# A change to a kernel

A Trainium2 kernel in raw Bass. Each change is traced through the code before it is run; then its result is given, and at the end why.

## The inputs

From the reference program:

~~~python
D_MODEL = 1024
BATCH = 1
SEQ = 256
DEPTH = 2
DEC_BATCH = 8
DEC_SEQ = 16
PAST_LEN = 128
CHUNK = 64
N_META = 16
MIX_WIDTH = D_MODEL
ATTN_WIDTH = MIX_WIDTH // 2
POOL_WIDTH = MIX_WIDTH - ATTN_WIDTH
HEAD_DIM = 64
N_HEADS = ATTN_WIDTH // (2 * HEAD_DIM)
POOL_WINDOWS = (2, 4, 8, 16)
N_POOL_GROUPS = len(POOL_WINDOWS)
POOL_GROUP_WIDTH = POOL_WIDTH // N_POOL_GROUPS
POOL_STATE = max(POOL_WINDOWS) - 1
IN_COLS = 3 * ATTN_WIDTH + POOL_WIDTH
N_EXPERTS = 16
N_EXPERT_GROUPS = 4
EXPERTS_PER_GROUP = N_EXPERTS // N_EXPERT_GROUPS
TOP_K = 2
D_EXPERT = D_MODEL // 2
Q_BLOCK = 128
ALPHA = (2 * DEPTH) ** 0.25
BETA = (8 * DEPTH) ** -0.25
LN_EPS = 1e-5
kernel_name = 'hybrid_stream_diffattn_pool_grouped_moe'
_drawn_inputs = setup_inputs
def setup_inputs(seed: int = 0) -> dict:
    key = jax.random.key(seed)
    ks = jax.random.split(key, 24)
    f32 = jnp.float32
    def nrm(k, shape, scale):
        return jax.random.normal(k, shape, f32) * scale
    v_col_scale = jnp.ones((IN_COLS,), f32).at[2 * ATTN_WIDTH:3 * ATTN_WIDTH].set(BETA)
    return {
        'x_prompt': nrm(ks[0], (BATCH, SEQ, D_MODEL), 1.0),
        'x_sample': nrm(ks[1], (DEC_BATCH, DEC_SEQ, D_MODEL), 1.0),
        'cache_k': nrm(ks[2], (DEPTH, DEC_BATCH, PAST_LEN, N_HEADS, 2 * HEAD_DIM), 1.0),
        'cache_v': nrm(ks[3], (DEPTH, DEC_BATCH, PAST_LEN, N_HEADS, 2 * HEAD_DIM), BETA),
        'state_pool': nrm(ks[4], (DEPTH, DEC_BATCH, POOL_STATE, POOL_WIDTH), 1.0),
        'meta_tokens': nrm(ks[5], (N_META, D_MODEL), 1.0),
        'ln_in_g': 1.0 + nrm(ks[6], (D_MODEL,), 0.05),
        'ln_in_b': nrm(ks[7], (D_MODEL,), 0.02),
        'w_in': nrm(ks[8], (DEPTH, D_MODEL, IN_COLS), D_MODEL ** -0.5) * v_col_scale,
        'lambda_qk': nrm(ks[9], (DEPTH, 4, HEAD_DIM), 0.1),
        'subln_w': 1.0 + nrm(ks[10], (DEPTH, 2 * HEAD_DIM), 0.05),
        'w_pool': nrm(ks[11], (DEPTH, N_POOL_GROUPS, POOL_GROUP_WIDTH, POOL_GROUP_WIDTH), POOL_GROUP_WIDTH ** -0.5),
        'pool_scale': 1.0 + nrm(ks[12], (DEPTH, POOL_WIDTH), 0.1),
        'w_out': nrm(ks[13], (DEPTH, MIX_WIDTH, D_MODEL), MIX_WIDTH ** -0.5 * BETA),
        'ln1_g': 1.0 + nrm(ks[14], (DEPTH, D_MODEL), 0.05),
        'ln1_b': nrm(ks[15], (DEPTH, D_MODEL), 0.02),
        'router_w': nrm(ks[16], (D_MODEL, N_EXPERTS), D_MODEL ** -0.5),
        'router_b': nrm(ks[17], (N_EXPERTS,), 0.01),
        'w_gate': nrm(ks[18], (DEPTH, N_EXPERTS, D_MODEL, D_EXPERT), D_MODEL ** -0.5),
        'w_up': nrm(ks[19], (DEPTH, N_EXPERTS, D_MODEL, D_EXPERT), D_MODEL ** -0.5),
        'w_down': nrm(ks[20], (DEPTH, N_EXPERTS, D_EXPERT, D_MODEL), D_EXPERT ** -0.5 * BETA),
        'ln2_g': 1.0 + nrm(ks[21], (DEPTH, D_MODEL), 0.05),
        'ln2_b': nrm(ks[22], (DEPTH, D_MODEL), 0.02),
    }
def setup_inputs(seed=0):
    import zlib
    import numpy as np
    out = dict(_drawn_inputs(seed))
    spreads = {}
    factors = {}
    for name, (base, spread) in spreads.items():
        noise = np.random.default_rng([zlib.crc32(name.encode()), seed]).standard_normal(out[name].shape)
        drawn = base * np.exp(spread * noise) if base else spread * noise
        out[name] = __import__('jax').numpy.asarray(drawn.astype(out[name].dtype))
    for name, factor in factors.items():
        out[name] = (out[name] * factor).astype(out[name].dtype)
    return out
~~~

## The kernel

This version passes the check below. Parts that the changes do not touch are left out, as marked.

~~~python
from contextlib import ExitStack
import numpy as np
import concourse.bass as bass
from concourse import mybir
F32 = mybir.dt.float32
F32R = mybir.dt.float32r
I32 = mybir.dt.int32
U32 = mybir.dt.uint32
ALU = mybir.AluOpType
ACT = mybir.ActivationFunctionType
X = mybir.AxisListType.X
DEPTH, D, NMETA, SEQ, DB, DS, PAST = 2, 1024, 16, 256, 8, 16, 128
P = 128
KT = D // P
HEADS, HD = 4, 64
AW = HEADS * 2 * HD
NTOK = NMETA + SEQ + DB * DS
TC = [16, 144, 272, 0]
TN = [128, 128, 128, 16]
# ... lines 20 to 22 left out
ALPHA = float((2 * DEPTH) ** 0.25)
# ... lines 24 to 36 left out
C_ID, C_LN, C_HALF, C_EARLY = 0, 128, 128 + 16 * NORMS, 130 + 16 * NORMS
# ... lines 38 to 41 left out
C_SUB, C_SCALE, C_RW, C_RB, C_END = (C_POOL + n for n in (64, 66, 74, 202, 218))
# ... lines 43 to 63 left out
    for col, first, n in ((C_D1, 128, 272), (C_D0, 0, 144)):
# ... lines 65 to 84 left out
def tiles_of(l):
    return range(4) if l + 1 < DEPTH else range(3)
# ... lines 87 to 90 left out
Q_, K_, V_, U_ = range(4)
# ... lines 92 to 124 left out
def program(nc, t, o):
    ctx = ExitStack()
    with ctx:
# ... lines 128 to 134 left out
        def sem(name):
            return ctx.enter_context(nc.semaphore(name))
        PS = ctx.enter_context(nc.psum_tensor("PS", [P, 8, 512], F32))
        ring = sb("ring", [P, SLOTS, CH])
        H = sb("H", [P, 4, D])
        FT = sb("FT", [P, KT, NTOK])
        QK = sb("QK", [P, 2 * HEADS * NTOK])
        CT = sb("CT", [P, C_END - 0])
        M = sb("M", [P, 7216])
        N = sb("N", [P, 5608])
# ... lines 145 to 147 left out
        cols = sb("cols", [P, DEPTH])
        lam = sb("lam", [P, 8])
        stats = sb("stats", [P, 4, 16])
        gates = sb("gates", [P, 4, 2])
# ... lines 152 to 162 left out
        V = M[:, 4416:6464].rearrange("p (t n) -> p t n", t=4)
# ... lines 164 to 189 left out
        rcp, best, first, pick, psum, total = (N[:, 150 + 2 * i:152 + 2 * i] for i in range(6))
        many = N[:, 162:166]
        where8 = sb("where8", [P, 8], U32)
        rw = CT[:, C_RW:C_RW + KT * NE].rearrange("p (k e) -> p k e", k=KT)
# ... lines 194 to 202 left out
        yb = [a.rearrange("p (k n) -> p k n", k=2) for a in (M[:, 0:2048], M[:, 2048:4096], QK[:, 0:2048],
                                                             N[:, 2816:4864])]
        gb = M[:, 4160:6208].rearrange("p (k n) -> p k n", k=2)
        lq = N[:, 2048:2560].rearrange("p (l n) -> p l n", l=DEPTH)
# ... lines 207 to 210 left out
        us = nc.dram_tensor("us", (DEPTH, DB, DS, AW), F32, kind="Internal").ap()
        landed = [sem(f"slot_landed{s}") for s in range(SLOTS)]
        x_in = [sem(f"x_in{j}") for j in range(4)]
        early_in, consts_in, lq_in, gb_in = sem("early_in"), sem("consts_in"), sem("lq_in"), sem("gb_in")
        ck_in, cv_in = sem("ck_in"), sem("cv_in")
        state_in, wpool_in = sem("state_in"), sem("wpool_in")
        lam_sum, lam_exp, lam_done, qz_zero = sem("lam_sum"), sem("lam_exp"), sem("lam_done"), sem("qz_zero")
        dve_step, pool_step, act_step = sem("dve_step"), sem("pool_step"), sem("act_step")
        ln_var, ln_rstd, z_done, h_done = sem("ln_var"), sem("ln_rstd"), sem("z_done"), sem("h_done")
        hx_ps, hx_dve, hx_act = sem("hx_ps"), sem("hx_dve"), sem("hx_act")
        proj_ps, proj_sb, qz_done = sem("proj_ps"), sem("proj_sb"), sem("qz_done")
        task_ps, task_act, task_dve = sem("task_ps"), sem("task_act"), sem("task_dve")
        score_ps, score_max, exp_done, w_done = sem("score_ps"), sem("score_max"), sem("exp_done"), sem("w_done")
        av_ps, sq_done, rs_done, o_scaled, mix_done = (
            sem("av_ps"), sem("sq_done"), sem("rs_done"), sem("o_scaled"), sem("mix_done"))
        cv_used = sem("cv_used")
        d4_done = sem("d4_done")
        k_out, v_out, u_out, us_out = sem("k_out"), sem("v_out"), sem("u_out"), sem("us_out")
        op_ps, res_done = sem("op_ps"), sem("res_done")
        xs_out = sem("xs_out")
        lg_ps, lg_max, ex_done, mask_done, rank_ps, rank_read = (
            sem("lg_ps"), sem("lg_max"), sem("ex_done"), sem("mask_done"), sem("rank_ps"), sem("rank_read"))
        hot_done, total_ps, idx_in, idx_ps, idx_ready, routed = (
            sem("hot_done"), sem("total_ps"), sem("idx_in"), sem("idx_ps"), sem("idx_ready"), sem("routed"))
        xg_in = [sem(f"xg_in{i}") for i in range(2)]
        xg_zero = sem("xg_zero")
        xt_ps, xt_hi, xt_lo = sem("xt_ps"), sem("xt_hi"), sem("xt_lo")
        up_hi, up_lo, up_used = sem("up_hi"), sem("up_lo"), sem("up_used")
        down_hi, down_lo, down_used = sem("down_hi"), sem("down_lo"), sem("down_used")
        silu_done, hid_done = sem("silu_done"), sem("hid_done")
# ... lines 241 to 247 stand in the diff
        rank_moved = sem("rank_moved")
        pool_past_wait = sem("pool_past_wait")
        block = ctx.enter_context(nc.Block())
        def dense_use(l, rb):
            return l + PAIRS * rb
        def round_use(l, rb, r):
# ... lines 254 to 256 left out
            return ring[:, s, j * SUB:(j + 1) * SUB], w_lo[:, c:c + SUB]
        def z_of(q):
            return Z1 if q in LN1 else Z2
        def order(q):
            return tuple(tiles_of((q - 1) // 2)) if q else (0, 1, 2, 3)
        def ln_count(q, n):
# ... lines 263 to 268 stand in the diff
                n = view.shape[-1]
                sp.dma_start(ring[:, s, :].rearrange("p (k n) -> p k n", n=n), view).then_inc(landed[s], 16)
            def expert(w, l, e):
                return w[l, bass.ds(e, 1), :, :].rearrange("o (k p) n -> p (o k) n", p=P)
            def load_up(l, e, s, E, dense):
                for n, (w, was) in enumerate((("w_gate", dense[0]), ("w_up", dense[1]))):
                    if was is None:
                        sp.wait_ge(up_used, 8 * E - 12 + 4 * n)
                    else:
                        sp.wait_ge(*was)
                    load(s + n, expert(t[w], l, e))
            def load_down(l, e, s, E, was):
                if was is None:
                    sp.wait_ge(down_used, 4 * E - 4)
                else:
                    sp.wait_ge(*was)
                load(s, expert(t["w_down"], l, e))
            def round_(l, E0, first_round):
                d = [(proj_ps, 16 * l + 1 + max(POS[4 * h + c] for c in range(4))) for h in range(HEADS)]
                d += [(op_ps, 4 * l + len(tiles_of(l))), (op_ps, 4 * l + len(tiles_of(l)))]
# ... lines 289 to 297 left out
                with sp.Fori(2, PAIRS) as i:
# ... lines 299 to 305 left out
            sp.dma_start(H[:, 0, :], t["x_prompt"][0, 0:P, :]).then_inc(x_in[0], 16)
            sp.dma_start(H[:, 1, :], t["x_prompt"][0, P:2 * P, :]).then_inc(x_in[1], 16)
            sp.dma_start(H[:, 2, :], t["x_sample"].rearrange("b t n -> (b t) n")).then_inc(x_in[2], 16)
            sp.dma_start(H[0:NMETA, 3, :], t["meta_tokens"]).then_inc(x_in[3], 16)
            for l in range(DEPTH):
# ... lines 311 to 313 left out
                for s in (0, 1, 3, 4, 5, 2) if l > 0 else range(SLOTS):
                    w, c = ("w_in", s) if s < 4 else ("w_out", s - 4)
                    if l > 0 and s == 3:
                        for j in range(4):
                            sp.wait_ge(y_in[j], 16 * l)
                    if l > 0:
                        sp.wait_ge(*last[s])
                    load(s, t[w][l, :, c * 512:(c + 1) * 512].rearrange("(k p) n -> p k n", p=P))
                    if l == 0 and s == 0:
                        for k, row in ((0, t["ln_in_g"]), (1, t["ln_in_b"])):
                            sp.dma_start(gb[:, k, :], row.partition_broadcast(P)).then_inc(gb_in, 16)
                        sp.dma_start(lq.rearrange("p l n -> p (l n)"),
                                     t["lambda_qk"].rearrange("l i d -> (l i d)").partition_broadcast(P)
                                     ).then_inc(lq_in, 16)
                        sp.dma_start(CT[:, C_EARLY:C_END], t["table"][:, C_EARLY:C_END]).then_inc(consts_in, 16)
                round_(l, 16 * rb, True)
                sp.wait_ge(routed, l + 1)
                more = sp.value_load(more_rounds[0:1, 0:1], min_val=0, max_val=3)
                R = more + 1
                with sp.If(more > 0):
# ... lines 334 to 339 stand in the diff
                pe.wait_ge(landed[s], 16 * (use + 1))
            def turn_z(q, n):
                j = order(q)[n]
                pe.wait_ge(z_done, ln_count(q, n))
                if 4 * q + n >= 2:
                    pe.wait_ge(hx_dve, 4 * q + n - 1)
                    pe.wait_ge(hx_act, 4 * q + n - 1)
                z = z_of(q)[n % 2]
                for half in range(2):
                    bank = 2 + half if q in LN1 else 2 + 2 * (n % 2) + half
                    if q in LN1 and n >= 1:
                        pe.wait_ge(hx_dve, 4 * q + n)
                        pe.wait_ge(hx_act, 4 * q + n)
                    for k in range(4):
                        mm = pe.transpose(PS[:, bank, k * P:k * P + TN[j]],
                                          z[0:TN[j], (4 * half + k) * P:(4 * half + k + 1) * P],
                                          ident[0:TN[j], 0:TN[j]])
                    mm.then_inc(hx_ps, 1)
            def logits(l, n):
                j, q = order(LN1[l])[n], LN1[l]
                pe.wait_ge(hx_dve, 4 * q + n + 1)
                pe.wait_ge(hx_act, 4 * q + n + 1)
                if n >= 2:
                    pe.wait_ge(rank_read, 4 * l + n - 1)
                if n >= 1:
                    pe.wait_ge(ex_done, 4 * l + n)
                for k in range(KT):
                    mm = pe.matmul(PS[0:TN[j], 4, 0:NE], FT[:, k, TC[j]:TC[j] + TN[j]], rw[:, k, :], start=(k == 0),
                                   stop=(k == KT - 1))
                mm.then_inc(lg_ps, 1)
            def rank(l, n):
                tiles = order(LN1[l])
                j = tiles[n]
                pe.wait_ge(ex_done, 4 * l + n + 1)
                pe.wait_ge(mask_done, 4 * l + n)
                for m in range(n):
                    i = tiles[m]
                    pe.matmul(PS[0:TN[j], 4, 64:64 + NE], ones[0:TN[i], 0:TN[j]], mask[0:TN[i], i, :], start=(m == 0),
                              stop=False)
                pe.wait_ge(mask_done, 4 * l + n + 1)
                pe.matmul(PS[0:TN[j], 4, 64:64 + NE], tri[0:TN[j], 0:TN[j]], mask[0:TN[j], j, :], start=(n == 0),
                          stop=True).then_inc(rank_ps, 1)
            def totals(l):
                tiles = order(LN1[l])
                pe.wait_ge(res_done, 4 * l + len(tiles))
                for n, j in enumerate(tiles):
                    mm = pe.matmul(PS[:, 6 * (len(tiles) % 2), 0:NE], ones[0:TN[j], :], mask[0:TN[j], j, :],
                                   start=(n == 0), stop=(n == len(tiles) - 1))
                mm.then_inc(total_ps, 1)
            def index_part(l, n, bank):
                tiles = order(LN1[l])
                j = tiles[n]
                for k in range(2):
                    mm = pe.matmul(PS[:, bank, 0:2 * NE], hot[k][0:TN[j], j, :], vals[0:TN[j], j, k, :],
                                   start=(n == 0 and k == 0), stop=(n == len(tiles) - 1 and k == 1))
# ... lines 395 to 400 left out
            def proj(l, m, use):
# ... lines 402 to 405 left out
                w = ring[:, h, :].rearrange("p (k n) -> p k n", k=KT)
                for k in range(KT):
                    mm = pe.matmul(PS[:, n % 2, 0:NTOK], w[:, k, c * P:(c + 1) * P], FT[:, k, :],
                                   start=(k == 0), stop=(k == KT - 1))
# ... lines 410 to 425 left out
            def rows_turned(l, kind, h):
# ... lines 427 to 429 left out
                for y, x in enumerate((1, 2) if kind == "u" else range(4)):
                    mm = pe.transpose(PS[0:TN[x], bank, y * P:(y + 1) * P], src[:, TC[x]:TC[x] + TN[x]], ident)
# ... lines 432 to 438 left out
            def scores(l, i):
# ... lines 440 to 446 left out
                for m in range(2):
                    r = slice(64 * m, 64 * m + 64)
                    if kind in ("frames1", "frames0"):
                        q0, n = (TC[1], 272) if kind == "frames1" else (TC[0], 144)
# ... lines 451 to 478 left out
            def av(l, i):
# ... lines 480 to 493 left out
                else:
# ... lines 495 to 501 left out
                    pe.sem_inc(cv_used, 1)
# ... lines 503 to 576 left out
            def out_proj(l, use):
                tiles = order(LN1[l])
# ... lines 579 to 610 left out
            def moe_round(l, rb, r):
# ... lines 612 to 650 left out
                def down(i, par, first):
# ... lines 652 to 654 left out
                    if not first:
                        pe.wait_ge(o_sb, E)
                    for j in range(4):
# ... lines 658 to 660 left out
                        for h in (h_hi, h_lo):
                            for half in range(2):
                                pe.matmul(PS[:, 5 + half, :], h[:, c], w_hi[j][:, half * 512:(half + 1) * 512],
                                          start=(j == 0 and h is h_hi), stop=False)
                        pe.wait_ge(down_lo, 4 * E + j + 1)
                        for half in range(2):
                            mm = pe.matmul(PS[:, 5 + half, :], h_hi[:, c], lo[:, half * 512:(half + 1) * 512],
                                           start=False, stop=(j == 3))
                        mm.then_inc(down_used, 1)
                def pair(i, first, last):
                    up(i, 0, first)
                    turn_x(i, 1)
                    if not first:
                        down(i - 1, 1, False)
                    turn_hid(i, 0, first)
# ... lines 676 to 678 left out
                    down(i, 0, first)
# ... lines 680 to 690 left out
            for l in range(DEPTH):
                if l > 0:
                    for n in range(4):
                        turn_z(LN2[l - 1], n)
                for j in range(4):
                    pe.wait_ge(hx_dve, 4 * LN2[l - 1] + j + 1 if l else j + 1)
                    pe.wait_ge(hx_act, 4 * LN2[l - 1] + j + 1 if l else j + 1)
# ... lines 698 to 701 left out
                moe_round(l, rb, 0)
# ... lines 703 to 705 left out
                with pe.If(more > 0):
                    with pe.Fori(1, R) as r:
                        pe.wait_ge(idx_in, rb + r - l)
                        for n in range(len(order(LN1[l]))):
                            mm = index_part(l, n, 7)
                        mm.then_inc(idx_ps, 1)
                        moe_round(l, rb, r)
                rb = rb + R
        @block.vector
        def _(dve):
            steps = [0]
            def did(ins):
                steps[0] += 1
                ins.then_inc(dve_step, 1)
                return steps[0]
            def after(n):
                dve.wait_ge(dve_step, n)
            def then(ins):
                after(did(ins))
            def ln_front(q, j):
                n = TN[j]
                st = stats[0:n, j, :]
                for half in range(2):
                    c = did(dve.bn_stats(st[:, 6 * half:6 * half + 6], H[0:n, j, half * 512:(half + 1) * 512]))
                after(c)
                then(dve.bn_aggr(st[:, 12:14], st[:, 0:12]))
                dve.tensor_scalar(st[:, 14:15], st[:, 13:14], EPS, None, ALU.add).then_inc(ln_var, 1)
            def ln_z(q, n):
                j = order(q)[n]
                rows = TN[j]
                st = stats[0:rows, j, :]
                dve.wait_ge(ln_rstd, ln_count(q, n))
                if 4 * q + n >= 2:
                    dve.wait_ge(hx_ps, 8 * q + 2 * n - 2)
                dve.tensor_scalar(z_of(q)[n % 2][0:rows], H[0:rows, j, :], st[:, 12:13], st[:, 15:16], ALU.subtract,
                                  ALU.mult).then_inc(z_done, 1)
            def ln_h_gain(q, n):
                j = order(q)[n]
                h = H[0:TN[j], j, :]
                if n == 0:
                    dve.wait_ge(gb_in, 32 * (q + 1))
                if q == LN2[-1]:
                    dve.wait_ge(ln_rstd, ln_count(q, n))
                then(dve.scalar_tensor_tensor(h, h, stats[0:TN[j], j, 12:13], gb[0:TN[j], 0, :], ALU.subtract,
                                              ALU.mult))
            def ln_h_shift(q, n):
                j = order(q)[n]
                h = H[0:TN[j], j, :]
                dve.scalar_tensor_tensor(h, h, stats[0:TN[j], j, 15:16], gb[0:TN[j], 1, :], ALU.mult, ALU.add
                                         ).then_inc(h_done, 1)
            def turned_h(q, n):
                j = order(q)[n]
                bank = 2 if q in LN1 else 2 + 2 * (n % 2)
# ... lines 759 to 765 stand in the diff
                last.then_inc(hx_dve, 1)
            def front(l, i):
                kind, h = UNITS[l][i]
                x = pr[i % 2]
                dve.wait_ge(score_ps, BASE[l] + i + 1)
                if i >= 2:
                    dve.wait_ge(dve_step, w_read[i - 2])
                sm = small[:, 12 * (i % 4):12 * (i % 4) + 12]
                if kind == "meta":
                    xm = x[0:NMETA].rearrange("p m n -> p (m n)")[:, 0:128].rearrange("p (g n) -> p g n", g=8)
                    mx = small[0:NMETA, 48:56]
                    then(dve.tensor_tensor(xm.rearrange("p (m h) n -> p m (h n)", m=2), PS[0:NMETA, 2:4, 0:64],
                                           CT[0:NMETA, C_DM:C_DM + 128].rearrange("p (m n) -> p m n", m=2), ALU.add))
# ... lines 779 to 783 left out
                then(dve.scalar_tensor_tensor(x[:, :, 0:n], CT[:, col:col + n].unsqueeze(1).broadcast_to([P, 2, n]),
                                              SLOPES[h] / SCALE, PS[:, 2:4, 0:n], ALU.mult, ALU.add))
                then(dve.tensor_reduce(sm[:, 0:2], x[:, :, 0:n], X, ALU.max))
                dve.tensor_scalar(sm[:, 2:4], sm[:, 0:2], -SCALE, None, ALU.mult).then_inc(score_max, 1)
            def back(l, i):
# ... lines 789 to 794 left out
                if kind == "meta":
                    xm = x[0:NMETA].rearrange("p m n -> p (m n)")[:, 0:128].rearrange("p (g n) -> p g n", g=8)
                    s = small[0:NMETA, 56:64]
                    then(dve.tensor_reduce(s, xm, X, ALU.add))
                    then(dve.reciprocal(small[0:NMETA, 64:72], s))
                    x2 = small[0:NMETA, 68:72]
                    then(dve.tensor_scalar(x2, x2, lam[0:NMETA, l:l + 1], None, ALU.mult))
                    then(dve.tensor_tensor(xm, xm, small[0:NMETA, 64:72].unsqueeze(2).broadcast_to([NMETA, 8, NMETA]),
                                           ALU.mult))
                    w_read[i] = did(dve.tensor_tensor(
                        Wt[0:NMETA, 0:64].rearrange("p (h n) -> p h n", h=HEADS), xm[:, 0:4, :], xm[:, 4:8, :],
                        ALU.add))
                else:
                    n = {"frames1": 272, "frames0": 144, "decode": 256}[kind]
                    then(dve.reciprocal(sm[:, 6:8], sm[:, 4:6]))
                    c = did(dve.tensor_scalar(sm[:, 8:9], sm[:, 7:8], lam[:, l:l + 1], None, ALU.mult))
                    c = did(dve.tensor_scalar(Wt[:, 0:n], x[:, 0, 0:n], sm[:, 6:7], None, ALU.mult))
                    after(c)
                    w_read[i] = did(dve.scalar_tensor_tensor(Wt[:, 0:n], x[:, 1, 0:n], sm[:, 8:9], Wt[:, 0:n],
                                                             ALU.mult, ALU.add))
                after(w_read[i])
                dve.sem_inc(w_done, 1)
# ... lines 817 to 840 left out
            def o_scale(l, i):
                dve.wait_ge(rs_done, BASE[l] + i + 1)
                if UNITS[l][i][0] == "meta":
                    bank = 4 + TASK[l]["meta_av", i] % 2
                    c = did(dve.tensor_tensor(Om, PS[0:NMETA, bank, :].rearrange("p (h e) -> p h e", h=HEADS),
                                              rs[0:NMETA, 12:16].unsqueeze(2).broadcast_to([NMETA, HEADS, P]),
                                              ALU.mult))
                    after(c)
                    dve.sem_inc(task_dve, 1)
                    dve.sem_inc(o_scaled, 1)
# ... lines 851 to 853 left out
                dve.tensor_scalar(Osb[i % 2], PS[:, 6 + i % 2, 0:P], rs[:, i:i + 1], None, ALU.mult
# ... lines 855 to 861 left out
            def choose(l, n):
                j = order(LN1[l])[n]
                p = slice(0, TN[j])
# ... lines 865 to 869 left out
                then(dve.scalar_tensor_tensor(sel[p], e, rcp[p, 0:1], rb_[p], ALU.mult, ALU.add))
                s4 = sel[p].rearrange("p (g e) -> p g e", g=NG)
                c = did(dve.tensor_tensor(pairs6[p, :, 0:3], s4[:, :, 0:3], s4[:, :, 1:4], ALU.add))
                c = did(dve.tensor_tensor(pairs6[p, :, 3:5], s4[:, :, 0:2], s4[:, :, 2:4], ALU.add))
# ... lines 874 to 888 left out
                dve.tensor_tensor(mask[p, j, :], oh[p, j, 0, :], oh[p, j, 1, :], ALU.add).then_inc(mask_done, 1)
# ... lines 890 to 902 left out
            def seat(l, n):
# ... lines 904 to 909 left out
                dve.sem_inc(rank_read, 1)
# ... lines 911 to 915 left out
            def index(rb, r, bank):
                dve.wait_ge(idx_ps, rb + r + 1)
                dve.tensor_scalar(idx[:, :, :], PS[:, bank, 0:2 * NE].rearrange("p (k e) -> p k e", k=2), FAR, None,
                                  ALU.add).then_inc(idx_ready, 1)
            def count_rounds(l):
                tiles = order(LN1[l])
# ... lines 922 to 942 left out
            def moe_round(l, rb, r):
# ... lines 944 to 962 left out
                def gated(i, par):
# ... lines 964 to 966 left out
                    dve.tensor_tensor(hid, hid, PS[:, 1, :], ALU.mult).then_inc(hid_done, 1)
# ... lines 968 to 1014 left out
            for l in range(DEPTH):
                then(dve.tensor_tensor(l4[:, l, 0:4:2, :], l4[:, l, 0:4:2, :], l4[:, l, 1:4:2, :], ALU.mult))
                last = dve.tensor_reduce(lam[:, 2 + 2 * l:4 + 2 * l], l4[:, l, 0:4:2, :], X, ALU.add)
                last.then_inc(lam_sum, 1)
            for n in range(4):
                ln_h_gain(0, n)
                ln_h_shift(0, n)
            dve.wait_ge(consts_in, 16)
            dve.wait_ge(lam_exp, 1)
            for l in range(DEPTH):
                then(dve.tensor_tensor(lam[:, l:l + 1], lam[:, 3 + 2 * l:4 + 2 * l], lam[:, 2 + 2 * l:3 + 2 * l],
                                       ALU.subtract))
                then(dve.tensor_scalar(lam[:, l:l + 1], lam[:, l:l + 1], -LAM_INIT[l], None, ALU.add))
                then(dve.tensor_scalar(cols[:, l:l + 1], CT[:, C_SUB + l:C_SUB + l + 1], 1.0 - LAM_INIT[l], None,
                                       ALU.mult))
            rb = 0
            for l in range(DEPTH):
# ... lines 1032 to 1047 left out
                q = LN1[l]
                tiles = order(q)
                for n, j in enumerate(tiles):
                    rows = TN[j]
                    dve.wait_ge(op_ps, 4 * l + n + 1)
                    b = 6 * (n % 2)
                    c = did(dve.scalar_tensor_tensor(H[0:rows, j, :], H[0:rows, j, :], ALPHA,
                                                     PS[0:rows, b:b + 2, :].rearrange("p k n -> p (k n)"), ALU.mult,
                                                     ALU.add))
                    after(c)
                    dve.sem_inc(res_done, 1)
# ... lines 1059 to 1062 left out
                    ln_h_gain(q, n)
                    if n + 1 < len(tiles):
                        ln_h_shift(q, n)
# ... lines 1066 to 1068 left out
                    if n + 1 == len(tiles):
                        ln_h_shift(q, n)
                    choose(l, n)
                    if n + 1 < len(tiles):
                        share(l, n)
                seat(l, len(tiles) - 1)
                index(rb, 0, 5)
                count_rounds(l)
                share(l, len(tiles) - 1)
                moe_round(l, rb, 0)
# ... lines 1079 to 1081 left out
                with dve.If(more > 0):
                    with dve.Fori(1, R) as r:
                        reseat(l, rb, r)
                        moe_round(l, rb, r)
                rb = rb + R
                q = LN2[l]
                tiles = tiles_of(l)
# ... lines 1089 to 1110 stand in the diff
                    for j in tiles:
                        ln_h_gain(q, j)
                        ln_h_shift(q, j)
        @block.scalar
        def _(act):
            def load_gb(q, g, b):
                for k, row in ((0, g), (1, b)):
                    act.dma_start(gb[:, k, :], row.partition_broadcast(P)).then_inc(gb_in, 16)
            def load_ck(l, h):
                if h > 0:
                    act.wait_ge(task_ps, TASK_BASE[l] + TASK[l]["past", h - 1] + 1)
                act.dma_start(M[:, 0:1024], t["cache_k"][l, h]).then_inc(ck_in, 16)
            def load_cv(l, h):
                if h > 0:
                    act.wait_ge(cv_used, HEADS * l + h)
                act.dma_start(M[:, 1024:2048], t["cache_v"][l, h]).then_inc(cv_in, 16)
            def turned_h(q, n):
# ... lines 1128 to 1136 stand in the diff
                y = yb[j][0:TN[j], 0, :]
                act.wait_ge(y_in[j], 16 * (l + 1))
                act.activation(y, y, ACT.Copy, scale=gates[0:TN[j], j, 0:1]).then_inc(y_scaled, 1)
            def proj(l, m):
                h, c, n = m // 4, m % 4, POS[m]
                act.wait_ge(proj_ps, 16 * l + n + 1)
                if c == V_ and h > 0:
                    act.wait_ge(task_ps, TASK_BASE[l] + TASK[l]["v", h - 1] + 1)
                dst = {Q_: qT[:, h, :], K_: kT[:, h, :], V_: vT, U_: D4[:, h, :]}[c]
                act.activation(dst, PS[:, n % 2, 0:NTOK], ACT.Copy).then_inc(proj_sb, 1)
# ... lines 1147 to 1150 left out
            def state_kept(l):
                bank, _ = task(l, "state", 0)
                act.activation(stT, PS[:, bank, 0:480].rearrange("p (g n) -> p g n", g=4),
                               ACT.Copy).then_inc(task_act, 1)
            def k_rows(l, h):
# ... lines 1156 to 1158 left out
                act.activation(kout[:, 0:3, :], PS[:, bank, 0:384].rearrange("p (t e) -> p t e", t=3), ACT.Copy)
                act.activation(kout[0:NMETA, 3, :], PS[0:NMETA, bank, 384:512], ACT.Copy).then_inc(task_act, 1)
# ... lines 1161 to 1166 left out
            def v_rows(l, h):
                bank, done = task(l, "v", h)
                dst = V[:, :, h * P:(h + 1) * P]
                act.activation(dst[:, 0:3, :], PS[:, bank, 0:384].rearrange("p (t e) -> p t e", t=3), ACT.Copy)
                act.activation(dst[0:NMETA, 3, :], PS[0:NMETA, bank, 384:512], ACT.Copy).then_inc(task_act, 1)
# ... lines 1172 to 1179 left out
            def u_rows(l, g):
# ... lines 1181 to 1183 left out
                else:
                    act.wait_ge(h_done, ln_count(LN2[l - 1], 3) if l else ln_count(0, 3))
                act.activation(uout, PS[:, bank, 0:256].rearrange("p (t e) -> p t e", t=2),
                               ACT.Copy).then_inc(task_act, 1)
# ... lines 1188 to 1192 left out
            def pooled(l, g):
                bank, _ = task(l, "pm", g)
                act.activation(D4[:, g, :], PS[:, bank, 0:NTOK], ACT.Copy,
                               scale=CT[:, C_SCALE + 4 * l + g:C_SCALE + 4 * l + g + 1]).then_inc(task_act, 1)
            def exps(l, i):
# ... lines 1198 to 1200 left out
                if kind == "meta":
                    xm = x[0:NMETA].rearrange("p m n -> p (m n)")[:, 0:128]
                    act.activation(xm, xm, ACT.Exp, scale=SCALE).then_inc(exp_done, 1)
# ... lines 1204 to 1206 left out
                for m in range(2):
                    last = act.activation(x[:, m, 0:n], x[:, m, 0:n], ACT.Exp, bias=sm[:, 2 + m:3 + m], scale=SCALE,
                                          accum_out=sm[:, 4 + m:5 + m])
                last.then_inc(exp_done, 1)
            def squared(l, i):
                if UNITS[l][i][0] == "meta":
                    bank, _ = task(l, "meta_av", i)
                    for g in range(HEADS):
                        last = act.activation(N[0:NMETA, P * g:P * g + P], PS[0:NMETA, bank, g * P:(g + 1) * P], ACT.Square,
                                              scale=P ** -0.5, accum_out=ssq[0:NMETA, 12 + g:13 + g])
                else:
                    act.wait_ge(av_ps, 12 * l + i + 1)
                    last = act.activation(squares, PS[:, 6 + i % 2, 0:P], ACT.Square, scale=P ** -0.5,
                                          accum_out=ssq[:, i:i + 1])
                last.then_inc(sq_done, 1)
            def mixed(l, i):
                kind, h = UNITS[l][i]
                bank, _ = task(l, "o", i)
                if kind == "meta":
                    last = act.activation(OT[:, :, 0:NMETA], PS[:, bank, 0:64].rearrange("p (h q) -> p h q", h=HEADS),
                                          ACT.Copy, scale=cols[:, l:l + 1])
                else:
                    c = {"frames0": TC[0], "frames1": TC[1], "decode": DEC}[kind]
                    last = act.activation(OT[:, h, c:c + P], PS[:, bank, 0:P], ACT.Copy, scale=cols[:, l:l + 1])
                last.then_inc(task_act, 1)
                act.wait_ge(task_act, emptied(l, TASK[l]["o", i])[1])
                act.sem_inc(mix_done, 1)
            def moe_round(l, rb, r):
                base = round_use(l, rb, r)
                E0 = 16 * (rb + r)
                def turned(i, par):
                    E = E0 + 2 * i + par
                    act.wait_ge(xt_ps, E + 1)
                    act.activation(x_hi[par][:, :].rearrange("p (b n) -> p b n", b=2), PS[:, 2:4, :], ACT.Copy
                                   ).then_inc(xt_hi, 1)
                def split_up(i, par, n, js):
                    E = E0 + 2 * i + par
                    for j in js:
# ... lines 1245 to 1252 left out
                        act.activation(w_hi[j][:, :], quarter(3 * par + n, j)[0], ACT.Copy).then_inc(up_hi, 1)
                def split_down(i, par, js, last=False):
                    E = E0 + 2 * i + par
                    for j in js:
# ... lines 1257 to 1262 left out
                        act.activation(w_hi[j][:, :], quarter(5 if par == 0 else 2, j)[0], ACT.Copy).then_inc(down_hi, 1)
# ... lines 1264 to 1267 left out
                def hid_turned(i, par):
                    E = E0 + 2 * i + par
                    act.wait_ge(ht_ps, E + 1)
                    act.activation(h_hi[:, :], PS[:, 4, :], ACT.Copy).then_inc(ht_hi, 1)
                def result(i, par):
# ... lines 1273 to 1276 left out
                    act.activation(ob[par].rearrange("p (b n) -> p b n", b=2), PS[:, 5:7, :], ACT.Copy
                                   ).then_inc(o_sb, 1)
                def pair(i, first, last):
                    split_up(i, 0, 0, range(3))
                    if not first:
# ... lines 1282 to 1286 left out
                    if not first:
# ... lines 1288 to 1291 left out
                    if not first:
# ... lines 1293 to 1314 left out
            for l in range(DEPTH):
# ... lines 1316 to 1319 left out
                for m in CHUNKS_AT[-1]:
                    proj(l, m)
                    if l == 0 and POS[m] == 0:
                        act.wait_ge(lam_sum, DEPTH)
# ... lines 1324 to 1355 left out
                load_gb(LN1[l], t["ln1_g"][l], t["ln1_b"][l])
                mixed(l, 11)
                for n, j in enumerate(order(LN1[l])):
                    turned_h(LN1[l], n)
                    if l == 0 and n == 0:
                        mixed(l, 12)
                    p = slice(0, TN[j])
# ... lines 1363 to 1366 left out
                moe_round(l, rb, 0)
# ... lines 1368 to 1370 left out
                with act.If(more > 0):
                    with act.Fori(1, R) as r:
                        moe_round(l, rb, r)
                rb = rb + R
                act.wait_ge(round_closed, rb)
                tiles = tiles_of(l)
                for j in tiles:
# ... lines 1378 to 1387 stand in the diff
                    act.wait_ge(comb, 4 * (l + 1))
            act.wait_ge(k_out, 48 * 4 * DEPTH)
            act.wait_ge(v_out, 48 * DEPTH)
            act.wait_ge(u_out, 128 * DEPTH)
            act.wait_ge(us_out, 16 * DEPTH)
        @block.gpsimd
        def _(pool):
            steps = [0]
            def then(ins):
                steps[0] += 1
                ins.then_inc(pool_step, 1)
                pool.wait_ge(pool_step, steps[0])
            half = CT[:, C_HALF:C_HALF + 1]
            def ln_power(q, n):
                p = slice(0, TN[order(q)[n]])
                j = order(q)[n]
# ... lines 1404 to 1409 stand in the diff
                if 4 * l + g > 0:
                    pool.wait_ge(d4_done, 4 * l + g)
                pool.memset(ue[:, 0:STATE], 0.0)
                pool.tensor_copy(ue[:, STATE:EXT], D4[:, g, 0:NMETA + SEQ])
                if g == 0:
                    pool.wait_ge(task_act, emptied(l, TASK[l]["state", 0])[1])
# ... lines 1416 to 1419 left out
                for n in range(g + 1):
                    dst = (wa, wb)[n % 2]
                    lo += s
                    then(pool.tensor_tensor(dst[:, lo:EW], src[:, lo:EW], src[:, lo - s:EW - s], ALU.add))
                    src, s = dst, 2 * s
            def pooling_means(l, g):
                dec = ue[:, EXT:EW].rearrange("p (b n) -> p b n", b=DB)
                win = (wa, wb)[g % 2]
                then(pool.tensor_tensor(win[:, STATE:STATE + NMETA], win[:, STATE:STATE + NMETA],
                                        CT[:, C_POOL + NMETA * g:C_POOL + NMETA * (g + 1)], ALU.mult))
                then(pool.tensor_scalar(win[:, STATE:EW], win[:, STATE:EW], 1.0 / WINDOWS[g], 0.0, ALU.mult, ALU.add))
# ... lines 1431 to 1435 left out
            def rms_power(l, i):
# ... lines 1437 to 1439 left out
                then(pool.tensor_scalar(rs[p, c], ssq[p, c], EPS, 0.0, ALU.add, ALU.add))
                pool.tensor_tensor(rs[p, c], rs[p, c], half[p, 0:1].broadcast_to([p.stop, n]), ALU.pow
                                   ).then_inc(rs_done, 1)
            last_row, last_result = pool.to_reg(NTOK - 1), pool.to_reg(2 * NTOK - 1)
            def gather(e):
                pool.indirect_dma_start(xg[e % 2], None, xs, bass.IndirectOffsetOnAxis(ap=idx[:, 0, e:e + 1], axis=0),
                                        bounds_check=last_row, oob_is_err=False).then_inc(xg_in[e % 2], 16)
            def rows_out(l, n):
# ... lines 1448 to 1454 stand in the diff
                gather(0)
                gather(1)
                for e in (2, 3):
# ... lines 1458 to 1463 stand in the diff
                        pool.sem_inc(pool_past_wait, 1)
                        gather(e + 4)
                    pool.wait_ge(o_sb, E0 + e + 1)
                    pool.sem_inc(pool_past_wait, 1)
                    pool.indirect_dma_start(ys, bass.IndirectOffsetOnAxis(ap=idx[:, 1, e:e + 1], axis=0), ob[e % 2],
                                            None, bounds_check=last_result, oob_is_err=False
                                            ).then_inc(scat[e % 2], 16)
                for par in range(2):
                    pool.wait_ge(scat[par], 16 * PAIRS * (rb + r + 1))
                pool.sem_inc(round_closed, 1)
# ... lines 1474 to 1478 left out
            for l in range(DEPTH):
# ... lines 1480 to 1490 left out
                tiles = order(LN1[l])
                for n in range(len(tiles)):
                    ln_power(LN1[l], n)
                    if n == 0:
                        pool.wait_ge(cv_used, HEADS * (l + 1))
                        pool.memset(M[:, 0:2048], 0.0).then_inc(xg_zero, 1)
                    if n >= 1:
                        rows_out(l, n - 1)
# ... lines 1499 to 1522 stand in the diff
         ("new_k_prompt", (DEPTH, 1, NMETA + SEQ, HEADS, 2 * HD)), ("new_v_prompt", (DEPTH, 1, NMETA + SEQ, HEADS, 2 * HD)),
         ("new_pool_prompt", (DEPTH, 1, STATE, AW)),
         ("new_k_sample", (DEPTH, DB, DS, HEADS, 2 * HD)), ("new_v_sample", (DEPTH, DB, DS, HEADS, 2 * HD)),
         ("new_pool_sample", (DEPTH, DB, STATE, AW))]
def layout(inputs):
    w, ck, cv = (np.asarray(inputs[n]) for n in ("w_in", "cache_k", "cache_v"))
    return {
        "table": table(inputs),
        "w_in": np.ascontiguousarray(w.reshape(DEPTH, D, 4, HEADS, P).transpose(0, 1, 3, 2, 4)).reshape(w.shape),
        "cache_k": np.ascontiguousarray(ck.transpose(0, 3, 4, 1, 2)).reshape(DEPTH, HEADS, P, DB * PAST),
        "cache_v": np.ascontiguousarray(cv.transpose(0, 3, 2, 1, 4)).reshape(DEPTH, HEADS, PAST, DB * P),
# ... lines 1534 to 1550 left out
~~~

## The check

Each version is built for the chip and then run in the instruction-level simulator with its race detector on. The run must end, and the outputs must be finite and agree with the reference within bounds. A version can fail by a data race, a semaphore race, a deadlock, NaN or inf, wrong values, a read of memory that it has not written, or a refusal by the build. The simulator fills memory that was never written with NaN and refuses most reads of bytes that still belong to an earlier tile. The race detector takes semaphore waits and drains, with what follows from them, as order. Queue order serves between TensorE's matmuls and transposes, except in the row-tile case below; on another engine it does not order a compute instruction's write after an earlier compute instruction's read, whatever the distance. It also counts as data races, when nothing orders them, two engines on one PSUM bank and 32-partition quadrant, reads included; two matmuls from different row tiles of one tiling mode into one bank and quadrant; and two Pool instructions in which different Q7 cores both read or both write the same 16 partitions, the cores being counted from each operand's start partition. A wait on an engine's compute instruction covers its earlier compute instructions. Most reads of SBUF or PSUM bytes last written under another tensor's name are refused, padding included.

## Change 1, to the kernel above

~~~diff
--- before.py
+++ after.py
@@ -241,7 +241,8 @@
         ht_ps, ht_hi, ht_lo, o_sb = sem("ht_ps"), sem("ht_hi"), sem("ht_lo"), sem("o_sb")
         scat = [sem(f"scattered{i}") for i in range(2)]
         round_closed = sem("round_closed")
-        y_scaled = sem("y_scaled")
+        y_scaled, y_added, h_gained, h_normed, h_scaled = (
+            sem("y_scaled"), sem("y_added"), sem("h_gained"), sem("h_normed"), sem("h_scaled"))
         y_in = [sem(f"y_in{i}") for i in range(4)]
         comb = sem("combined")
         y_out = sem("y_out")
@@ -263,6 +264,7 @@
             return sum(len(order(p)) for p in range(q)) + n + 1
         LN1 = [1, 3]
         LN2 = [2, 4]
+        DVE_TURNS = [4, 4, 1, 4]
         @block.sync
         def _(sp):
             def load(s, view):
@@ -334,6 +336,11 @@
                     with sp.Fori(1, R) as r:
                         round_(l, 16 * (rb + r), False)
                 rb = rb + R
+            for j in tiles_of(DEPTH - 1):
+                dst = o["y_prompt"][0, P * j:P * (j + 1), :] if j < 2 else o["y_sample"].rearrange("b t n -> (b t) n")
+                sp.wait_ge(h_done, ln_count(LN2[-1], j))
+                sp.dma_start(dst, H[:, j, :]).then_inc(y_out, 16)
+            sp.wait_ge(y_out, 48)
         @block.tensor
         def _(pe):
             def chunk(s, use):
@@ -759,7 +766,7 @@
                 dve.wait_ge(hx_ps, 8 * q + 2 * n + 1)
                 if q == 0 and n == 0:
                     dve.wait_ge(early_in, 16)
-                for k in range(4):
+                for k in range(DVE_TURNS[q]):
                     c = C_LN + 16 * q + k
                     last = dve.tensor_scalar(FT[:, k, TC[j]:TC[j] + TN[j]], PS[:, bank, k * P:k * P + TN[j]],
                                              CT[:, c:c + 1], CT[:, c + KT:c + KT + 1], ALU.mult, ALU.add)
@@ -1089,22 +1096,30 @@
                 for j in tiles:
                     n = TN[j]
                     y = yb[j][0:n]
-                    dve.wait_ge(y_scaled, 4 * l + j + 1)
-                    then(dve.scalar_tensor_tensor(y[:, 0, :], y[:, 1, :], gates[0:n, j, 1:2], y[:, 0, :], ALU.mult,
-                                                  ALU.add))
-                    c = did(dve.scalar_tensor_tensor(H[0:n, j, :], H[0:n, j, :], ALPHA, y[:, 0, :], ALU.mult, ALU.add))
+                    h = H[0:n, j, :]
+                    if j == 0:
+                        dve.wait_ge(h_scaled, l + 1)
+                        dve.wait_ge(y_scaled, 4 * l + 1)
+                        then(dve.tensor_tensor(h, h, y[:, 0, :], ALU.add))
+                    else:
+                        dve.wait_ge(y_added, 3 * l + j)
+                    c = did(dve.scalar_tensor_tensor(h, y[:, 1, :], gates[0:n, j, 1:2], h, ALU.mult, ALU.add))
                     after(c)
                     dve.sem_inc(comb, 1)
                     ln_front(q, j)
                     if l + 1 == DEPTH:
-                        ln_h_gain(q, j)
-                        ln_h_shift(q, j)
+                        if j >= 1:
+                            ln_h_gain(q, j - 1)
+                            dve.sem_inc(h_gained, 1)
                     else:
                         if j >= 1:
                             ln_z(q, j - 1)
                         if j >= 2:
                             turned_h(q, j - 2)
-                if l + 1 < DEPTH:
+                if l + 1 == DEPTH:
+                    ln_h_gain(q, 2)
+                    ln_h_shift(q, 2)
+                else:
                     ln_z(q, 3)
                     turned_h(q, 2)
                     turned_h(q, 3)
@@ -1128,9 +1143,10 @@
                 j = order(q)[n]
                 bank = 3 if q in LN1 else 3 + 2 * (n % 2)
                 act.wait_ge(hx_ps, 8 * q + 2 * n + 2)
-                for k in range(4, KT):
+                for k in range(DVE_TURNS[q], KT):
                     c = C_LN + 16 * q + k
-                    last = act.activation(FT[:, k, TC[j]:TC[j] + TN[j]], PS[:, bank, (k - 4) * P:(k - 4) * P + TN[j]],
+                    b = bank - 1 + k // 4
+                    last = act.activation(FT[:, k, TC[j]:TC[j] + TN[j]], PS[:, b, k % 4 * P:k % 4 * P + TN[j]],
                                           ACT.Identity, bias=CT[:, c + KT:c + KT + 1], scale=CT[:, c:c + 1])
                 last.then_inc(hx_act, 1)
             def scale_y(l, j):
@@ -1378,10 +1394,14 @@
                     act.dma_start(yb[j][0:TN[j]],
                                   ys.rearrange("(k r) n -> k r n", k=2)[:, P * j:P * j + TN[j], :]
                                   .rearrange("k r n -> r k n")).then_inc(y_in[j], 16)
-                    if j == 0:
-                        load_gb(LN2[l], t["ln2_g"][l], t["ln2_b"][l])
+                load_gb(LN2[l], t["ln2_g"][l], t["ln2_b"][l])
                 for j in tiles:
                     scale_y(l, j)
+                if l + 1 == DEPTH:
+                    for j in range(2):
+                        act.wait_ge(h_gained, j + 1)
+                        act.activation(H[:, j, :], H[:, j, :], ACT.Copy, scale=stats[:, j, 15:16]
+                                       ).then_inc(h_normed, 1)
                 if l + 1 < DEPTH:
                     for j in tiles:
                         turned_h(LN2[l], j)
@@ -1404,6 +1424,20 @@
                 pool.wait_ge(ln_var, ln_count(q, n))
                 pool.tensor_tensor(stats[p, j, 15:16], stats[p, j, 14:15], half[p, 0:1], ALU.pow
                                    ).then_inc(ln_rstd, 1)
+            def h_prepared(l):
+                for j in tiles_of(l):
+                    h = H[0:TN[j], j, :]
+                    last = pool.tensor_scalar(h, h, ALPHA, 0.0, ALU.mult, ALU.add)
+                last.then_inc(h_scaled, 1)
+            def y_summed(l, j):
+                h = H[0:TN[j], j, :]
+                pool.wait_ge(h_scaled, l + 1)
+                pool.wait_ge(y_scaled, 4 * l + j + 1)
+                pool.tensor_tensor(h, h, yb[j][0:TN[j], 0, :], ALU.add).then_inc(y_added, 1)
+            def h_shifted(q, n):
+                h = H[:, n, :]
+                pool.wait_ge(h_normed, n + 1)
+                pool.tensor_tensor(h, h, gb[:, 1, :], ALU.add).then_inc(h_done, 1)
             def pooling_sums(l, g):
                 pool.wait_ge(proj_sb, 16 * l + POS[chunk_of(U_, g)] + 1)
                 dec = ue[:, EXT:EW].rearrange("p (b n) -> p b n", b=DB)
@@ -1448,7 +1482,7 @@
                 j = order(LN1[l])[n]
                 pool.wait_ge(h_done, ln_count(LN1[l], n))
                 pool.dma_start(xs[P * j:P * j + TN[j], :], H[0:TN[j], j, :]).then_inc(xs_out, 16)
-            def moe_round(l, rb, r):
+            def moe_round(l, rb, r, first):
                 E0 = 16 * (rb + r)
                 pool.wait_ge(idx_ready, rb + r + 1)
                 pool.sem_inc(pool_past_wait, 1)
@@ -1458,6 +1492,8 @@
                     pool.wait_ge(xt_ps, E0 + e - 1)
                     pool.sem_inc(pool_past_wait, 1)
                     gather(e)
+                if first:
+                    h_prepared(l)
                 for e in range(NE):
                     if e + 4 < NE:
                         pool.wait_ge(xt_ps, E0 + e + 3)
@@ -1499,24 +1535,22 @@
                 rows_out(l, len(tiles) - 1)
                 pool.wait_ge(xg_zero, l + 1)
                 pool.wait_ge(xs_out, 64 * l + 16 * len(tiles_of(l)))
-                moe_round(l, rb, 0)
+                moe_round(l, rb, 0, True)
                 pool.wait_ge(routed, l + 1)
                 more = pool.value_load(more_rounds[0:1, 0:1], min_val=0, max_val=3)
                 R = more + 1
                 with pool.If(more > 0):
                     with pool.Fori(1, R) as r:
-                        moe_round(l, rb, r)
+                        moe_round(l, rb, r, False)
                 rb = rb + R
                 q = LN2[l]
                 tiles = tiles_of(l)
                 for j in tiles:
+                    if j + 1 < len(tiles):
+                        y_summed(l, j + 1)
                     ln_power(q, j)
-                    if l + 1 == DEPTH:
-                        dst = o["y_prompt"][0, P * j:P * (j + 1), :] if j < 2 else o["y_sample"].rearrange(
-                            "b t n -> (b t) n")
-                        pool.wait_ge(h_done, ln_count(q, j))
-                        pool.dma_start(dst, H[:, j, :]).then_inc(y_out, 16)
-            pool.wait_ge(y_out, 48)
+                    if l + 1 == DEPTH and j >= 1:
+                        h_shifted(q, j - 1)
 _INS = ["x_prompt", "x_sample", "cache_k", "cache_v", "state_pool", "meta_tokens", "ln_in_g", "ln_in_b", "w_in",
         "lambda_qk", "w_pool", "w_out", "ln1_g", "ln1_b", "w_gate", "w_up", "w_down", "ln2_g", "ln2_b"]
 _OUTS = [("y_prompt", (1, SEQ, D)), ("y_sample", (DB, DS, D)),
~~~

### Trace

1. The diff, hunk by hunk.
- New semaphores `y_added, h_gained, h_normed, h_scaled`.
- `DVE_TURNS = [4, 4, 1, 4]`, indexed by `q`.
- SP now waits on `h_done`, stores `H[:, j, :]` to the outputs and waits `y_out` 48.
- Vector `turned_h` handles `range(DVE_TURNS[q])` blocks of FT.
- The Vector combine keeps tile 0's first add and leaves tiles 1 and up to Pool. In the last layer it does gains for all tiles but the shift for tile 2 only.
- Scalar `turned_h` handles `range(DVE_TURNS[q], KT)` from bank `b = bank - 1 + k // 4`.
- Scalar's `load_gb` moves behind all y loads, and `h_normed` work is added on `H[:, 0:2, :]`.
- Pool gains `h_prepared`, `y_summed` and `h_shifted`; `moe_round` gains `first`; Pool's output stores and its `y_out` wait go.

2. Index range of `DVE_TURNS`. `turned_h` is called with `q` = 0, with LN1 values 1 and 3, and with `LN2[l]` only under `l + 1 < DEPTH`, so 2. Four entries cover 0 to 3, and `q` = 4 never indexes the list.

3. Bank arithmetic on Scalar. For `q` = 1 or 3, `bank` = 3 and k = 4..7 give `b` = 3-1+1 = 3, column `k % 4 * P`, as before. For `q` = 2, n = 0: `bank` = 3; k = 1..3 give `b` = 2, columns 128..511; k = 4..7 give `b` = 3. For n = 1: `bank` = 5, so 4 then 5. PE writes each half to `2 + 2 * (n % 2) + half`, that is 2 and 3, then 4 and 5. The data read are the right ones: block k sits at its own column. Together Vector (k = 0) and Scalar (k = 1..7) fill all eight FT blocks, so values are fine.

4. Who touches bank 2 for `q` = 2, n = 0? Vector: `bank = 2 if q in LN1 else 2 + 2 * (n % 2)` = 2, reading columns 0..127 after `dve.wait_ge(hx_ps, 8 * q + 2 * n + 1)` = 17. Scalar: k = 1, 2, 3 read bank 2, columns 128..511, after `act.wait_ge(hx_ps, 8 * q + 2 * n + 2)` = 18. Both cover all 128 partitions. Before the change Vector had k = 0..3 in bank 2 and Scalar k = 4..7 in bank 3, so they never met. Now two engines read one bank and quadrant. The Trainium skill's PSUM page says that such an access pair collides even when both are reads and at disjoint columns.

5. Is there an order between these two reads? From Vector to Scalar: Vector signals `hx_dve` with its last block. Scalar's `turned_h` waits only on `hx_ps`. The 18th `hx_ps` comes from PE's half 1 of turn_z(2, 0); the mid-turn wait `if q in LN1 and n >= 1` does not apply to `q` = 2, and the wait at the top, `hx_dve >= 4 * q + n - 1` = 7, concerns earlier turns. So 18 does not imply this Vector read.
From Scalar to Vector: at j = 2, Vector waits `y_added` 2, `ln_rstd`, and, in `ln_z(q, 1)`, `hx_ps >= 8 * q + 2 * n - 2` = 16. Then `turned_h(q, 0)` waits 17. None of these follows from a Scalar read of bank 2: Scalar's `y_scaled` increments lie before its `turned_h` calls in its queue. The reads are unordered.

6. A middle and a last trip. n = 1: bank 4; Vector waits 19, Scalar 20; PE's top wait is `hx_dve >= 8`, again older. n = 3: Vector waits 23, Scalar 24; PE's turn_z(2, 3) waits `hx_dve >= 10`, which covers n = 1 only. Tile 3 has 16 token columns but all 128 partitions, so bank 4 is shared there too. Every n of `q` = 2 has the unordered pair.

7. The `h_done` semaphore at `q` = 4: can different increments meet one wait? `ln_count(4, j)` = 4+4+4+3+j+1 = 16, 17, 18. Increments come from Pool `h_shifted(4, 0)` and `h_shifted(4, 1)` and from Vector `ln_h_shift(q, 2)`. Pool's order is y_summed(1), ln_power(0), y_summed(2), ln_power(1), h_shifted(0), ln_power(2), h_shifted(1). Vector's tile 2 gain waits `ln_rstd` at `ln_count(4, 2)`, raised by ln_power(2), which lies after h_shifted(0). So the 16th is tile 0's. But h_shifted(1) comes after ln_power(2) and needs `h_normed` 2, and Vector waits for neither before shifting tile 2. The 17th may be tile 2's, and SP would then store `H[:, 1, :]` before Pool's shift. This is a second fault, a semaphore race, in the final layer only.

8. The remaining Pool work. `h_prepared` writes H in round 0 after `pool.wait_ge(xs_out, ...)`, so the row stores have finished reading; `rows_out` waited every `h_done` of LN1, so Vector's writes are done. `y_summed` waits `h_scaled` and `y_scaled` 4l + j + 1. `y_added` counts 3 in layer 0; layer 1 waits 3 + j with two increments, 4 and 5: consistent. Tile 0 on Vector waits `h_scaled` l + 1 and `y_scaled`. No cycle: y_summed(j + 1) precedes ln_power(j) in Pool's queue and depends only on Scalar and older Pool work.

9. Last-layer chain on tiles 0 and 1. Vector's gain is completed by `then` before `h_gained`; the Scalar scale reads `stats[..15]`, covered by Vector's `ln_rstd` wait; Pool waits `h_normed`, and the shift row in `gb` is covered by Vector's `gb_in` wait at n = 0. These operands are SBUF only, so Pool can access them.

10. Weighing. Step 5's pair occurs between layers 0 and 1, on every schedule unordered, and is met before step 7's, which lies at the end of layer 1. The forecast is a data race in the form of a PSUM bank conflict: Vector's k = 0 read against Scalar's k = 1..3 reads of banks 2 and 4. The semaphore race on `h_done` ranks second.

Verdict before the run: it fails with a data race (chance of passing: 3 in 100).

### Result

The version failed with a data race.

~~~text
PsumBankConflict: PSUM bank conflict (core 0): DVE READ(PS) and the earlier Activation READ(PS) both use PSUM bank 2, partitions 0-31, and nothing orders them: the earlier instruction is Activation instruction #438 and engine DVE is only synchronized with Activation instructions through #434.
Prior Instruction I-10198 : ACT Activation out=[dt.float32@FT_set+1216:[[3200, 128], [1, 128]]] in=[dt.float32@PS_set+1408:[[4096, 128], [1, 128]], dt.float32@CT_set+171:[[1616, 128], [1, 1]], dt.float32@CT_set+163:[[1616, 128], [1, 1]], 0] func=ActivationFunctionType.Identity 
Current Instruction I-7370 : DVE TensorScalarPtr wait:S[hx_ps]>=17 out=[dt.float32@FT_set+16:[[3200, 128], [1, 128]]] in=[dt.float32@PS_set+1024:[[4096, 128], [1, 128]], dt.float32@CT_set+160:[[1616, 128], [1, 1]], dt.float32@CT_set+168:[[1616, 128], [1, 1]]] op0=AluOpType.mult reverse0=False op1=AluOpType.add reverse1=False apply_transpose=False is_tensor_scalar_addr=False is_scalar_tensor_tensor=False is_tensor_tensor_scan=False negate_second_output=False  update:S[hx_dve]++1
~~~

## Trying a fix

Steps 4 and 5 found it: I-7370 is Vector's k = 0 read, I-10198 Scalar's k = 3 read, both in bank 2. Scalar must wait for that tile's `hx_dve`. Step 7's `h_done` race needs Vector's last shift held behind Pool's second.

~~~diff
--- before.py
+++ after.py
@@ -1119,4 +1119,5 @@
                 if l + 1 == DEPTH:
                     ln_h_gain(q, 2)
+                    dve.wait_ge(h_done, ln_count(q, 1))
                     ln_h_shift(q, 2)
                 else:
@@ -1144,4 +1145,6 @@
                 bank = 3 if q in LN1 else 3 + 2 * (n % 2)
                 act.wait_ge(hx_ps, 8 * q + 2 * n + 2)
+                if DVE_TURNS[q] < 4:
+                    act.wait_ge(hx_dve, 4 * q + n + 1)
                 for k in range(DVE_TURNS[q], KT):
                     c = C_LN + 16 * q + k
~~~

For `q` = 2, `hx_dve` reaches 9 to 12 only after Vector's read of each tile, and PE's `hx_act` wait guards bank reuse. Scalar has finished every `scale_y` by then, so no cycle forms. At the end Vector waits for 17, which needs only Pool and Scalar work already released by `h_gained`; the increments become 16, 17, 18 in tile order. The left-out lines keep some risk of a further hidden fault. Chance of passing: 85 in 100.

The patched version passed the check.

The run confirms that both added waits build and finish, with no race or deadlock reported; the patched version was not run on a chip. The patch cures the bank conflict and closes step 7's race, which no run tested alone. It gives up some overlap: k = 4..7 use another bank and now wait too. The forecast's "already released by `h_gained`" leaves out `ln_power(2)`, which waits `ln_var`; Vector raises that before its second `h_gained`, so the new wait closes no cycle.

## Why change 1 failed

The rule is in the check's text and on the Trainium skill's PSUM page: two engines must not touch one bank and quadrant unordered, reads included. Before the change, Vector's and Scalar's blocks of a tile lay in separate banks.

On a chip, overlapping Vector and Scalar reads of one bank and quadrant raise an error and mostly return wrong data, by that page's measurement, so harm is possible; not run.

The trace in hindsight. Steps 4 and 5 decided it: the shared bank, then waits with no order between the readers.

Step 6's further pairs were not run in the failing version, since the simulator stopped at n = 0. Step 7's second fault was not run either, but the printed code supports it: tile 2's `h_done` increment was ordered neither after SP's wait for 17 nor after Pool's second increment. In the patched version it comes after that increment, and so is safe.

To carry over. When work on data in PSUM is resplit between two engines, list which bank and 32-partition quadrants each engine reads or writes for each block, and check that none is shared unless the two accesses are ordered.
